# A change to a kernel

A Trainium2 kernel in raw Bass. Each change is traced through the code before it is run; then its result is given, and at the end why.

## The inputs

From the reference program:

~~~python
D_MODEL = 1024
BATCH = 1
SEQ = 512
DEPTH = 1
EPS = 1e-6
CONV_WIDTH = 4
N_BRANCHES = 3
GMLP_WIDTH = D_MODEL
GMLP_GROUPS = 8
GMLP_GROUP_DIM = GMLP_WIDTH // GMLP_GROUPS
GMLP_CHUNK = 128
LRU_WIDTH = D_MODEL
LRU_HEADS = 8
LRU_HEAD_DIM = LRU_WIDTH // LRU_HEADS
LRU_C = 8.0
SSD_WIDTH = D_MODEL
SSD_HEAD_DIM = 64
SSD_HEADS = SSD_WIDTH // SSD_HEAD_DIM
SSD_GROUPS = 4
SSD_HEADS_PER_GROUP = SSD_HEADS // SSD_GROUPS
SSD_STATE = 128
SSD_CHUNK = 128
SSD_CONV_DIM = SSD_WIDTH + 2 * SSD_GROUPS * SSD_STATE
MLP_HIDDEN = 4 * D_MODEL
GMLP_IN = 2 * GMLP_WIDTH
LRU_IN = 2 * LRU_WIDTH
SSD_IN = SSD_WIDTH + SSD_CONV_DIM + SSD_HEADS
GATE_IN = N_BRANCHES * D_MODEL
D_IN = GMLP_IN + LRU_IN + SSD_IN + GATE_IN
SPLIT_POINTS = (GMLP_IN,
                GMLP_IN + LRU_IN,
                GMLP_IN + LRU_IN + SSD_WIDTH,
                GMLP_IN + LRU_IN + SSD_WIDTH + SSD_CONV_DIM,
                GMLP_IN + LRU_IN + SSD_IN)
DEPTH_2 = 2
MEM_LEN = 256
D_FF = 2816
def setup_inputs(seed=0):
    out = dict(first_inputs(seed))
    for name, value in second_inputs(seed + 1).items():
        if name != "x":
            out[name + "_2"] = value
    return out
def setup_inputs(seed=0):
    import zlib
    import numpy as np
    out = dict(_drawn_inputs(seed))
    spreads = {}
    factors = {'lru_b_r': 5.982,
     'lru_b_i': 3.912,
     'ffn1_norm_2': 5.429,
     'mix_norm_2': 3.491,
     'conf_dw_b_2': 6.214,
     'conf_ln_g_2': 36.245,
     'conf_ln_b_2': 36.623,
     'xa_norm_2': 8.0,
     'mem_norm_2': 8.0,
     'ffn2_norm_2': 8.0,
     'final_norm_2': 32.283}
    for name, (base, spread) in spreads.items():
        noise = np.random.default_rng([zlib.crc32(name.encode()), seed]).standard_normal(out[name].shape)
        drawn = base * np.exp(spread * noise) if base else spread * noise
        out[name] = __import__('jax').numpy.asarray(drawn.astype(out[name].dtype))
    for name, factor in factors.items():
        out[name] = (out[name] * factor).astype(out[name].dtype)
    return out
~~~

## The kernel

This version passes the check below. Parts that the changes do not touch are left out, as marked.

~~~python
from contextlib import ExitStack
import numpy as np
import concourse.bass as bass
from concourse import mybir
P = 128
S = 512
D = 1024
KT = D // P
NB = S // P
MEM = 256
EPS = 1e-6
LN_EPS_2 = 1e-5
# ... lines 13 to 19 left out
IDX_SCALE = 0.0625
# ... lines 21 to 56 left out
P0, NPAIR, KTS = {}, {}, {}
_at = 0
for _name, _n, _k in PHASES:
    P0[_name], NPAIR[_name], KTS[_name] = _at, _n, _k
# ... lines 61 to 65 left out
BY_TOKEN = [P0[f"{_n}{_l}"] + _i for _n in ("vv",) for _l in range(2) for _i in range(NPAIR[f"{_n}{_l}"])]
# ... lines 67 to 92 left out
def loop_pairs(eng, name, body, unroll=False, peel=0):
# ... lines 94 to 109 left out
        self.sem, self.name, self.n = sem, name, 0
    def mark(self, *key):
        self.n += 1
        Signal.marks[self.name, key] = self.n
        return 1
    def at(self, *key):
        return Signal.marks.get((self.name, key), 1)
HALF = S // 2
BLOCKED = [f"down{_p}" for _p in range(3)] + [f"{_f}d{_l}{_i}" for _l in range(2) for _f in ("f1", "f2") for _i in range(2)]
BEFORE_BLOCKED = {PHASES[_i][0]: PHASES[_i + 1][0] for _i in range(len(PHASES) - 1) if PHASES[_i + 1][0] in BLOCKED}
A11, S1, S2, A12, S3, S4, A22 = range(7)
FIRST, MIX1, MIX2, SECOND, MIX3, THIRD, MIX4 = range(7)
D12, D12O, D32, D14 = range(4)
# ... lines 123 to 126 left out
def build_program(nc, A, out):
    names = [n for n, _, _ in PHASES]
    last_pair = TOTAL - 1
    with ExitStack() as ctx:
# ... lines 131 to 149 left out
        temps = sb("temps", [P, 6 * S])
        stat = sb("stat", [P, S])
# ... lines 152 to 155 left out
        arena = sb("arena", [P, size])
# ... lines 157 to 161 left out
        def at(off, *shape):
            n = int(np.prod(shape))
            assert off + n <= size, (off, shape, size)
            v = arena[:, off:off + n]
            if len(shape) == 1:
                return v
            dims = "abcd"[:len(shape)]
            return v.rearrange(f"p ({' '.join(dims)}) -> p {' '.join(dims)}", **dict(zip(dims[:-1], shape[:-1])))
# ... lines 170 to 185 left out
        norm_a, norm_v = signal("s_norm_act"), signal("s_norm_vector")
# ... lines 187 to 202 left out
        block_p = signal("s_block_product")
        sum_p = signal("s_weight_block_sum_pool")
        sum_v, op_a, op_v = signal("s_weight_block_sum"), signal("s_weight_block_hi"), signal("s_weight_block_lo")
        seed_a, gone_v = signal("s_bank_seeded"), signal("s_block_evacuated")
        mix_v, mix_a, mix_lo_v = signal("s_token_mix"), signal("s_token_mix_hi"), signal("s_token_mix_lo")
        T = S
# ... lines 209 to 235 left out
        c_gate = arena[:, 24 * T:32 * T]
# ... lines 237 to 241 left out
        head_row = [at((24 + i) * T, T) for i in range(2)]
        acs_rows = nc.dram_tensor("acs_rows", [16, S], F32, kind="Internal")
# ... lines 244 to 249 stand in the diff
        qi = arena[:, 14 * T:16 * T]
        ki = arena[:, 16 * T:17 * T]
        kw = arena[0:INDEX, 21 * T:22 * T]
        twofold = arena[0:64, 18 * T:18 * T + 2 * P].rearrange("p (a b) -> p a b", a=2)
# ... lines 254 to 275 left out
        def source(name, i):
            nk = KTS[name]
# ... lines 278 to 307 left out
            if name[0] == "f":
                layer, part = int(name[3]), int(name[4])
# ... lines 310 to 319 left out
            first = {"conv": 0, "q": 1280, "k": 1792, "vv": 2304, "qidx": 2816}
# ... lines 321 to 341 left out
        def raw_part(n, k):
            part = raw[:, n % 2, 4 * k:4 * k + 4, :] if n in BY_TOKEN else raw[:, n % 2, :, k * P:(k + 1) * P]
# ... lines 344 to 391 left out
            return name, i, k, P0[name] + i
        def kv_finished(i):
# ... lines 394 to 406 stand in the diff
            return w[:, s_ // 2, 4 * (s_ % 2):4 * (s_ % 2) + nk // 2, :]
        def mlp_mix(p):
            v = arena[:, (10 + 2 * (p % 2)) * T:(12 + 2 * (p % 2)) * T]
# ... lines 410 to 412 left out
        def last_mix(name):
            return mlp_mix(3) if name[0] == "d" else ffn_mix((P0[name] - 1) % 2)
# ... lines 415 to 506 left out
                        pe.wait_ge(conv_p.sem, conv_p.at("add", l, adds["conf", CONV_TAPS - 1, k]))
# ... lines 508 to 589 left out
        def _(pe):
# ... lines 591 to 629 left out
            def pair(name, i, n, q, first, second, width, ready=None, after=None):
                if not isinstance(n, int) or n >= 2:
                    pe.wait_ge(s_free, n - 1)
                for k, (hi, lo) in enumerate((first, second)):
# ... lines 634 to 636 left out
                    if after and isinstance(i, int):
                        after(i, k)
            xn, y = (xn_hi, xn_lo), (y_hi, y_lo)
            normed, branch = (n_hi, n_lo), (b_hi, b_lo)
            def gemm(name, first, second=None, width=S, unroll=False, ready=None, after=None):
# ... lines 642 to 648 stand in the diff
                    j, ins = 7 * i + m, None
                    w_h, w_l = slot(w_hi, j, nk), slot(w_lo, j, nk)
                    for p in tiles:
                        if i == 0 and m in (FIRST, SECOND, THIRD):
                            kt = 2 * p + (m != FIRST)
                            pe.wait_ge(s_yl, BASE[name][2] - (nk - 1 - kt))
                        elif i == 0:
                            pe.wait_ge(mix_lo_v.sem, mix_lo_v.at(name, p, {MIX1: D12, MIX2: D12O, MIX3: D32, MIX4: D14}[m]))
                        if m in (FIRST, SECOND, THIRD):
# ... lines 658 to 665 left out
                    if tiles[-1] == nk // 2 - 1 and m < MIX4:
                        ins.then_inc(block_p.sem, block_p.mark(name, i, m))
                    elif tiles[-1] == nk // 2 - 1:
                        ins.then_inc(s_mm, 2)
                for i in range(4):
# ... lines 671 to 675 left out
                    elif i:
                        pe.wait_ge(gone_v.sem, gone_v.at(name, i - 2, "x"))
                    x, y, z, extra = accumulators(name, i)
                    pe.wait_ge(op_v.sem, op_v.at(name, i, A11))
                    product(i, FIRST, x, every, True)
                    pe.wait_ge(op_v.sem, op_v.at(name, i, S1))
                    if i:
                        pe.wait_ge(gone_v.sem, gone_v.at(name, i - 1, "q22"))
                    product(i, MIX1, extra, every, True)
                    pe.wait_ge(op_v.sem, op_v.at(name, i, S2))
                    pe.wait_ge(seed_a.sem, seed_a.at(name, i, "y"))
                    if i:
                        product(i, MIX2, x, every, False)
                        pe.wait_ge(op_v.sem, op_v.at(name, i, A12))
                        product(i, SECOND, y, every, False)
                    else:
                        product(i, MIX2, x, every[:-1], False)
                        pe.wait_ge(op_v.sem, op_v.at(name, i, A12))
# ... lines 694 to 701 stand in the diff
                    pe.wait_ge(op_v.sem, op_v.at(name, i, S4))
                    product(i, THIRD, x, every, False)
# ... lines 704 to 711 stand in the diff
                pe.wait_ge(norm_v.sem, norm_v.at("summed", r, KT - 1))
                pe.matmul(bank[:, 0:n], ones, stat[:, 0:n], start=True, stop=True)\
# ... lines 714 to 719 left out
            def sums_after_first(r):
                return lambda i, k: norm_pe(r) if (i, k) == (0, 0) else None
            def y_ready(base, nk):
                def ready(k, kt):
                    if k == 0:
                        pe.wait_ge(s_yl, base - (nk - 1 - kt))
# ... lines 726 to 732 left out
            for j in range(KT):
                if j % 4 == 0:
                    pe.wait_ge(norm_v.sem, norm_v.at("xs", j // 4, 2))
                    pe.wait_ge(norm_a.sem, norm_a.at("xs", j // 4, 3))
# ... lines 737 to 873 left out
            def panel_of_gb(p):
                i, k = p // 2, p % 2
                n = P0["gb"] + i
                if p == 0:
                    pe.wait_ge(lru_v.sem, lru_v.at("lo", KT - 1))
# ... lines 879 to 887 left out
            def group_sums(g):
                bank = take(("zsum", g), (z_v, ("var", g)))
                for k in range(2):
                    pe.wait_ge(z_a.sem, z_a.at("square", g, k))
# ... lines 892 to 903 left out
            def both_sums(i, k):
                if (i, k) == (0, 0):
                    norm_pe(2)
                    bank = take(("norm", 4), (norm_v, ("var", 4)))
                    pe.wait_ge(norm_v.sem, norm_v.at("summed", 4, KT - 1))
                    pe.matmul(bank[:, :], ones, tmp(4), start=True, stop=True).then_inc(full.sem, full.mark("norm", 4))
            def memory(i, k):
                if (i, k) == (0, 0):
                    pe.wait_ge(s_mem, 16)
# ... lines 913 to 919 stand in the diff
                    pe.wait_ge(norm_a.sem, norm_a.at("gained", 3))
                    for t in range(NB):
# ... lines 922 to 976 left out
            for l in range(2):
                def ffn(f, r):
# ... lines 979 to 990 stand in the diff
                    return lambda i, k: between_panels(l, first_panel[name] + 2 * i + k)
# ... lines 992 to 995 left out
                for kt in range(KT):
                    pe.wait_ge(norm_v.sem, norm_v.at("lo", r + 1, kt))
                    for t, (a, b) in enumerate(((w_hi, hi), (w_hi, lo), (w_lo, hi))):
                        m = pe.matmul(G[2 * (n % 2) + 1][0:INDEX, :], a[:, 1, kt, 0:INDEX], b[:, kt * S:(kt + 1) * S],
                                      start=(kt == 0 and t == 0), stop=(kt == KT - 1 and t == 2))
# ... lines 1001 to 1026 left out
            pe.wait_ge(norm_v.sem, norm_v.at("summed", 14, KT - 1))
# ... lines 1028 to 1031 left out
            pe.wait_ge(norm_a.sem, norm_a.at("gained", KT - 1))
# ... lines 1033 to 1037 left out
        def ssd_act(act, link, after_panel_of_gb):
            for g in range(4):
# ... lines 1040 to 1044 left out
                def exponentials(r):
# ... lines 1046 to 1051 left out
                    part = slice(64 * (r % 2), 64 * (r % 2) + 64)
# ... lines 1053 to 1079 left out
                    act.wait_ge(conv_p.sem, conv_p.at("add", l, a - 4))
                ins = act.activation(tap_buffers[a % 4], src, ACT.Copy, scale=w)
            ins.then_inc(conv_a.sem, conv_a.mark("product", l, kind_, t, k))
        def mem_hi(act, l, j):
            act.activation(cut(normed_for(f"xk{l}")[0], j)[:, 0:MEM], cut(memn, j, MEM), ACT.Copy, scale=col("mem_norm_2", 8 * l + j))\
               .then_inc(norm_a.sem, norm_a.mark("mem_hi", l, j))
# ... lines 1086 to 1110 left out
                    act.wait_ge(conv_v.sem, conv_v.at("stat", l, 1))
# ... lines 1112 to 1189 left out
        def _(act):
            chain = [0]
            def link(ins):
                chain[0] += 1
                ins.then_inc(s_act, 1)
                act.wait_ge(s_act, chain[0])
# ... lines 1196 to 1210 left out
            def evacuate(name, store, unroll=False):
                def body(i, n, q, landed):
                    for k in range(2):
                        prep(n, q, landed, k)
                        if k == 0 and (not isinstance(n, int) or n >= 1):
                            act.wait_ge(s_free, n)
                        product(n, k)
                        ins = store(i, k, G[2 * q + k])
                        if k == 1:
                            ins.then_inc(s_free, 1)
                loop_pairs(act, name, body, unroll=unroll)
            def squared_relu(name, r=None):
                def body(i, n, q, landed):
                    def square(k):
# ... lines 1225 to 1229 left out
                    first = r is not None and isinstance(i, int) and i == 0
                    down = BEFORE_BLOCKED.get(name)
                    last = down and isinstance(i, int) and i == NPAIR[name] - 1
# ... lines 1233 to 1256 left out
            def swiglu(name, r=None, more=None):
                def body(i, n, q, landed):
                    down = BEFORE_BLOCKED.get(name)
                    last = down and i == NPAIR[name] - 1
                    if last:
                        operand_hi(down, 0, A11)
                        operand_hi(down, 0, S1)
                        mix_hi(down, i // 2, D12, ffn_mix(q))
                        act.wait_ge(s_ao, 2 * i + (BASE[name][0] + 1))
                        act.activation(tmp(q), tmp(q), ACT.Silu).then_inc(s_yh, 1)
                        operand_hi(down, 0, S2)
                        operand_hi(down, 0, A12)
                        seed(down, 0, "y")
                        mix_hi(down, i // 2, D12O, ffn_mix(q))
                        act.wait_ge(s_ao, 2 * i + (BASE[name][0] + 2))
                        act.activation(cut(inner_of(name)[0], i), tmp(2 + q), ACT.Copy).then_inc(s_yh, 1)
                        mix_hi(down, i // 2, D32, ffn_mix(q))
                        return
                    prep(n, q, landed, 0)
                    if name == "f1u00" and isinstance(i, int) and i == 0:
                        act.wait_ge(norm_v.sem, norm_v.at("var", 4))
                        act.activation(tmp(4), tmp(4), ACT.Sqrt).then_inc(norm_a.sem, norm_a.mark("std", 4))
                        root(2)
                    elif r is not None and isinstance(i, int) and i == 0:
                        root(r)
                    act.wait_ge(s_ao, 2 * i + (BASE[name][0] + 1))
                    act.activation(tmp(q), tmp(q), ACT.Silu).then_inc(s_yh, 1)
                    prep(n, q, landed, 1)
                    act.wait_ge(s_ao, 2 * i + (BASE[name][0] + 2))
                    act.activation(cut(inner_of(name)[0], i), tmp(2 + q), ACT.Copy).then_inc(s_yh, 1)
                    if down and i % 2:
                        for kind_ in (D12, D12O, D32, D14):
                            mix_hi(down, i // 2, kind_, ffn_mix(q))
                    if more:
                        more(i)
                loop_pairs(act, name, body, peel=0 if r is None else 2, unroll=name in BEFORE_BLOCKED or bool(more))
            def operand_hi(name, i, m):
                n, nk, j = P0[name] + i, KTS[name], 7 * i + m
                if m == A11:
                    act.wait_ge(s_load[n % 2], LANDED[n])
                elif m in (S1, S3):
                    act.wait_ge(sum_p.sem, sum_p.at(name, i, m))
                elif m in (S2, S4):
                    act.wait_ge(sum_v.sem, sum_v.at(name, i, m))
                if i == 0 and m < A12:
                    act.wait_ge(s_mm, 2 * n - (m != S2))
                elif m == A12:
                    act.wait_ge(s_mm, 2 * n)
                else:
                    act.wait_ge(block_p.sem, block_p.at(name, *((i, m - 4) if m > A12 else (i - 1, m + 3))))
                ins = act.activation(slot(w_hi, j, nk), operand(n, m, nk), ACT.Copy)
                if m == A22:
                    ins.then_inc(s_whi, 2)
                else:
                    ins.then_inc(op_a.sem, op_a.mark(name, i, m))
            def next_half_hi(name, x):
                n = P0[name] + 4
                k, half = x // 2, slice(4 * (x % 2), 4 * (x % 2) + 4)
                act.wait_ge(s_load[n % 2], LANDED[n])
                if x < 3:
                    act.wait_ge(block_p.sem, block_p.at(name, 3, SECOND + x))
# ... lines 1318 to 1327 left out
            def seed(name, i, which):
                x, y, z, _ = accumulators(name, i)
                act.wait_ge(block_p.sem, block_p.at(name, i, FIRST if which == "y" else MIX2))
                if which == "y" and i:
                    act.wait_ge(gone_v.sem, gone_v.at(name, i - 1, "y"))
                else:
# ... lines 1334 to 1360 stand in the diff
                    for k in range(2):
                        prep(n, q, landed, k)
                        if more:
                            more(i, k, n)
                loop_pairs(act, name, body, unroll=bool(more))
            def root(r, n=S):
                act.wait_ge(norm_v.sem, norm_v.at("var", r))
                act.activation(stat[:, 0:n], stat[:, 0:n], ACT.Sqrt).then_inc(norm_a.sem, norm_a.mark("std", r))
            def norm_tile(r, j, gain=None, g0=0):
                if gain:
                    act.activation(cut(norm_buffers(r)[0], j), cut(h, j), ACT.Copy, scale=col(gain, g0 + j))\
                       .then_inc(norm_a.sem, norm_a.mark("hi", r, j))
                if j >= 3:
                    act.wait_ge(norm_v.sem, norm_v.at("summed", r, j - 2))
                act.activation(tmp(j % 2) if j else stat[:, :], cut(h, j), ACT.Square)\
                   .then_inc(norm_a.sem, norm_a.mark("square", r, j))
            def follow(name, r, gain=None, g0=0, more_of=None):
                def more(i, k, n):
                    if k == 0:
                        act.wait_ge(norm_v.sem, norm_v.at("h", r, 2 * i))
                    else:
                        act.wait_ge(s_free, n + 1)
                    norm_tile(r, 2 * i + k, gain, g0)
                    if more_of:
                        more_of(2 * i + k)
                only_prep(name, more)
            def gained_square(j):
                if j >= 3:
                    act.wait_ge(norm_v.sem, norm_v.at("summed", 4, j - 2))
                act.activation(tmp(2 + j % 2) if j else tmp(4), cut(h, j), ACT.Square, scale=col("final_norm_g", j))\
                   .then_inc(norm_a.sem, norm_a.mark("square", 4, j))
            def gained(j):
                act.activation(cut(h_gained, j), cut(h, j), ACT.Copy, scale=col("final_norm_2", j))\
                   .then_inc(norm_a.sem, norm_a.mark("gained", j))
# ... lines 1395 to 1404 left out
            for t in (2, 3):
                act.wait_ge(s_x[t], 16)
                act.activation(temps[:, t % 2 * D:(t % 2 + 1) * D], x_in[:, t, :], ACT.Square, scale=1.0 / 32.0,
                               accum_out=x_sums[:, t:t + 1]).then_inc(norm_a.sem, norm_a.mark("square", 0, t))
            act.wait_ge(norm_v.sem, norm_v.at("var", 0))
            act.activation(x_sums, x_sums, ACT.Sqrt).then_inc(norm_a.sem, norm_a.mark("std", 0))
            act.wait_ge(norm_v.sem, norm_v.at("rstd", 0))
            for o in range(2):
                act.activation(xs[:, 3, o * S:(o + 1) * S], x_in[:, 3, o * S:(o + 1) * S], ACT.Copy, scale=x_rstd[:, 3:4])\
                   .then_inc(norm_a.sem, norm_a.mark("xs", o, 3))
# ... lines 1415 to 1417 left out
            for j in range(KT):
                act.wait_ge(full.sem, full.at("xs", j))
                act.activation(cut(n_hi, j), B[BANK.get(("xs", j), 0)][:, :], ACT.Copy, scale=col("norm_mix_g", j))\
                   .then_inc(norm_a.sem, norm_a.mark("hi", 0, j))
# ... lines 1422 to 1427 left out
            act.activation(dt_exp[0:16, :], dt_abs[0:16, :], ACT.Exp, scale=-1.0).then_inc(ssd_a.sem, ssd_a.mark("exp"))
# ... lines 1429 to 1531 left out
            def xbc_silu(j):
                act.wait_ge(xbc_v.sem, xbc_v.at("conv", j))
                if j == 8:
                    act.wait_ge(lru_v.sem, lru_v.at("lo", KT - 1))
# ... lines 1536 to 1556 left out
            def after_panel_of_gb(p):
# ... lines 1558 to 1560 left out
                if k == 0:
# ... lines 1562 to 1564 left out
                    act.activation(tmp(5), G[0][:, :], ACT.Tanh, bias=half_bias[:, i:i + 1], scale=0.5).then_inc(s_ao, 1)
            ssd_act(act, link, after_panel_of_gb)
            def group_squares(g):
                for k in range(2):
# ... lines 1569 to 1572 left out
                    act.activation(tmp(k), cut(xbc, 2 * g + k), ACT.Square).then_inc(z_a.sem, z_a.mark("square", g, k))
            def group_root(g):
                act.wait_ge(z_v.sem, z_v.at("var", g))
                act.activation(stat[:, :], stat[:, :], ACT.Sqrt).then_inc(z_a.sem, z_a.mark("std", g))
# ... lines 1577 to 1629 left out
            for p in range(4):
                squared_relu(f"up{p}", None if p else 1)
# ... lines 1632 to 1642 stand in the diff
                    c = i // 2 - 1
                    act.wait_ge(trig_v.sem, trig_v.at("angle", c))
                    act.activation(sincos[:, c, :], ang[2 + c], ACT.Sin).then_inc(trig_a.sem, trig_a.mark(c))
# ... lines 1646 to 1654 stand in the diff
                            follow(f"{f}d{l}{part}", 9, "ffn1_norm_2", 8)
                        else:
                            follow(f"{f}d{l}{part}", 14, more_of=gained)
                r = 4 + 5 * l
                ffn("f1", r)
                mix = [(name, i, k) for name in MIX for i in range(NPAIR[name + "0"]) for k in range(2)]
                for p, (name, i, k) in enumerate(mix):
# ... lines 1662 to 1693 left out
                    if p in index_heads:
                        b, heads = index_heads[p]
                        w = (b + 1) * P
                        for x in heads:
# ... lines 1698 to 1700 left out
                            act.activation(relus[x % 2][:, 0:w], B[BANK.get(("idx", l, b, x), 0)][:, 0:w], ACT.Relu,
                                           scale=IDX_SCALE).then_inc(dsa_a.sem, dsa_a.mark("idx", l, b, x))
# ... lines 1703 to 1716 left out
            act.activation(x_sums, x_sums, ACT.Sqrt).then_inc(norm_a.sem, norm_a.mark("std", 14))
# ... lines 1718 to 1722 left out
        def ssd_dve(dve, link, after_panel_of_gb):
# ... lines 1724 to 1728 left out
            def differences(g, r):
                hh = 4 * g + r
                before = ((hh - 2) // 4, (hh - 2) % 4)
                d = head_decay[r % 2]
                dve.wait_ge(ssd_a.sem, ssd_a.at("row", g, r))
                if hh >= 2:
                    dve.wait_ge(ssd_v.sem, ssd_v.at("m", *before))
# ... lines 1736 to 1836 left out
        def dsa_dve(dve, link, l, lo_of, prep_lo):
# ... lines 1838 to 1841 left out
                   .then_inc(conv_v.sem, conv_v.mark("stat", l, 0))
                dve.wait_ge(conv_v.sem, conv_v.at("stat", l, 0))
# ... lines 1844 to 1876 left out
            for i in range(-3, len(steps)):
                if i == square_step + 1:
                    dve.wait_ge(full.sem, full.at("cln", l, 1))
                    dve.tensor_scalar(stat[:, :], B[BANK.get(("cln", l, 1), 0)][:, :], 1.0 / 256, LN_EPS_2, ALU.mult, ALU.add)\
                       .then_inc(conv_v.sem, conv_v.mark("stat", l, 1))
# ... lines 1882 to 1904 left out
                if i == root_step + 1:
                    for k in range(2):
                        dve.tensor_tensor(cv[k], cv[k], stat[:, :], ALU.mult).then_inc(conv_v.sem, conv_v.mark("ln", l, k))
# ... lines 1908 to 1937 left out
        def _(dve):
            count = {"n": 0, "more": 0}
            def link(ins):
                count["n"] += 1
                ins.then_inc(s_dve, 1)
                dve.wait_ge(s_dve, count["more"] + count["n"])
            def chained(name, body, per_pair, unroll, peel=0, extra=0):
                base = count["n"]
                def wrapped(i, n, q, landed):
                    first = isinstance(i, int) and i == 0
# ... lines 1948 to 1968 left out
            def only_prep(name, extra=None):
# ... lines 1970 to 1974 left out
                loop_pairs(dve, name, body, unroll=bool(extra) or P0[name] < 2)
# ... lines 1976 to 1978 left out
                return dve.tensor_tensor(dst, value, hi.bitcast(F32), ALU.subtract)
            def operand_sum(name, i, m):
# ... lines 1981 to 1987 stand in the diff
            def operand_lo(name, i, m):
                n, nk, j = P0[name] + i, KTS[name], 7 * i + m
                if m == A22:
                    dve.wait_ge(s_whi, 2 * n + 2)
                else:
                    dve.wait_ge(op_a.sem, op_a.at(name, i, m))
                ins = lo_of(slot(w_lo, j, nk), operand(n, m, nk), slot(w_hi, j, nk))
                if m == A22:
                    ins.then_inc(s_wlo, 2)
                else:
                    ins.then_inc(op_v.sem, op_v.mark(name, i, m))
            def next_half_lo(name, x):
                n = P0[name] + 4
                k, half = x // 2, slice(4 * (x % 2), 4 * (x % 2) + 4)
                if x % 2:
                    dve.wait_ge(s_whi, 2 * n + k + 1)
                else:
                    dve.wait_ge(op_a.sem, op_a.at(name, "next", k))
                ins = lo_of(w_lo[:, k, half, :], raw[:, n % 2, half, k * P:(k + 1) * P], w_hi[:, k, half, :])
                if x % 2:
                    ins.then_inc(s_wlo, 1)
            def mix_value(name, p, kind_, values, even, odd):
                e1, e2, o1, o2 = even[:, 0:HALF], even[:, HALF:S], odd[:, 0:HALF], odd[:, HALF:S]
                if kind_ == D12:
                    ins = dve.tensor_tensor(values[kind_], e1, e2, ALU.subtract)
                elif kind_ == D32:
                    ins = dve.tensor_tensor(values[kind_], o2, e2, ALU.subtract)
                else:
                    before, o = (D12, o2) if kind_ == D12O else (D12O, o1)
                    dve.wait_ge(mix_v.sem, mix_v.at(name, p, before))
                    ins = dve.scalar_tensor_tensor(values[kind_], values[before], -1.0, o, ALU.mult, ALU.subtract)
                ins.then_inc(mix_v.sem, mix_v.mark(name, p, kind_))
# ... lines 2020 to 2031 stand in the diff
                for i in range(4):
                    x, y, z, extra = accumulators(name, i)
                    if i:
                        last_of(i - 1)
# ... lines 2036 to 2080 stand in the diff
                    operand_lo(name, 0, S2)
                if at_ == 3:
                    operand_lo(name, 0, A12)
            def last_tiles(name):
                q = (P0[name] - 1) % 2
                return (tmp(4), tmp(5)) if name[0] == "d" else (tmp(3 - q), tmp(2 + q))
            def residual(name, scale=1.0, more=None):
# ... lines 2088 to 2119 left out
            def norm_tile(r, j, gain=None, g0=0):
                if gain:
                    dve.wait_ge(norm_a.sem, norm_a.at("hi", r, j))
# ... lines 2123 to 2125 left out
                if j:
                    if j > 1:
                        dve.wait_ge(norm_v.sem, norm_v.at("summed", r, j - 1))
                    dve.wait_ge(norm_a.sem, norm_a.at("square", r, j))
# ... lines 2130 to 2135 left out
            def norm_rstd(r, n=S, dst=rstd):
                dve.wait_ge(norm_a.sem, norm_a.at("std", r))
                link(dve.reciprocal(dst[:, 0:n], stat[:, 0:n]))
            def squared_relu(name, r=None):
                def body(i, n, q, landed):
                    first = r is not None and isinstance(i, int) and i == 0
                    down = BEFORE_BLOCKED.get(name)
                    last = down and isinstance(i, int) and i == NPAIR[name] - 1
                    def low(k):
                        dve.wait_ge(s_yh, 2 * i + (BASE[name][1] + k + 1))
                        lo_of(cut(y_lo, 2 * i + k), tmp(4 + k), cut(y_hi, 2 * i + k)).then_inc(s_yl, 1)
                    if first:
# ... lines 2148 to 2154 stand in the diff
                        norm_rstd(r)
                        prep_lo(n, q, 1)
                    dve.wait_ge(s_free, n)
                    if not last:
                        dve.wait_ge(s_wlo, 2 * n + 3)
                    for k in range(2):
# ... lines 2161 to 2167 left out
                        ins = dve.tensor_tensor(tmp(4 + k), tmp(2 * q + k), tmp(2 * q + k), ALU.mult)
                        if last and k == 0:
# ... lines 2170 to 2177 stand in the diff
                    if last:
                        for kind_ in (D12O, D32):
                            mix_value(down, i, kind_, mlp_mix(i), tmp(4), tmp(5))
                        first_operands(down, 3)
                        mix_lo(down, i, D12O, mlp_mix(i))
                        low(1)
                        mix_lo(down, i, D32, mlp_mix(i))
                        return
                    if not first:
# ... lines 2187 to 2197 left out
            def swiglu(name, r=None, more=None):
                def body(i, n, q, landed):
                    first = r is not None and isinstance(i, int) and i == 0
# ... lines 2201 to 2205 left out
                    last = down and i == NPAIR[name] - 1
# ... lines 2207 to 2270 left out
            def gained_square(j):
                if j:
                    if j > 1:
                        dve.wait_ge(norm_v.sem, norm_v.at("summed", 4, j - 1))
                    dve.wait_ge(norm_a.sem, norm_a.at("square", 4, j))
# ... lines 2276 to 2319 left out
            dve.wait_ge(norm_a.sem, norm_a.at("square", 0, NB - 1))
# ... lines 2321 to 2603 left out
            for p in range(4):
                squared_relu(f"up{p}", None if p else 1)
# ... lines 2606 to 2627 stand in the diff
            def angles(i):
                if i == 0:
# ... lines 2630 to 2637 left out
                if i in (2, 4):
                    for part in TURN[1:]:
                        link(dve.scalar_tensor_tensor(ang[2 + c], ang[0], -part, ang[2 + c], ALU.mult, ALU.add))
                    link(dve.tensor_scalar(ang[2 + c], ang[2 + c], (1 - c) * np.pi / 2, PI, ALU.add, ALU.min))
                    dve.tensor_scalar(ang[2 + c], ang[2 + c], -PI, None, ALU.max).then_inc(trig_v.sem, trig_v.mark("angle", c))
# ... lines 2643 to 2653 stand in the diff
                            follow(f"{f}d{l}{part}", 0.5, 9, "ffn1_norm_2", 8)
                        else:
                            follow(f"{f}d{l}{part}", 0.5, 14)
                r = 4 + 5 * l
                ffn("f1", r)
# ... lines 2659 to 2663 left out
                for p, (name, i, k) in enumerate(mix):
# ... lines 2665 to 2668 left out
                    if p == 1:
# ... lines 2670 to 2674 left out
                        dve.wait_ge(norm_a.sem, norm_a.at("std", r + 1))
                        dve.reciprocal(rstd[:, :], stat[:, :]).then_inc(rope_v.sem, rope_v.mark("rstd", l))
# ... lines 2677 to 2750 left out
            dve.wait_ge(norm_a.sem, norm_a.at("std", 14))
# ... lines 2752 to 2762 left out
        def _(pool):
# ... lines 2764 to 2781 left out
                    pool.wait_ge(ssd_v.sem, ssd_v.at("seg", (hh - 2) // 4, (hh - 2) % 4))
                pool.dma_start(head_row[hh % 2], acs_rows[hh:hh + 1, :].to_broadcast([P, S])).then_inc(s_row[hh % 2], 16)
# ... lines 2784 to 2802 stand in the diff
                    if t > 1:
                        pool.wait_ge(conv_p.sem, conv_p.at("add", l, adds[kind_, t - 1, k]))
                    for x in range(2):
                        part = slice(x * S // 2, (x + 1) * S // 2)
                        ins = pool.tensor_tensor(acc[:, part], acc[:, part], tap_buffers[a % 4][:, part], ALU.add)
                    ins.then_inc(conv_p.sem, conv_p.mark("add", l, a))
                    if (kind_, t, k) == ("short", 2, 1):
                        for x in range(2):
# ... lines 2811 to 2817 stand in the diff
    ones = np.ones((P, P), np.float32)
    causal = (i[None, :] >= i[:, None]).astype(np.float32)
# ... lines 2820 to 2851 left out
~~~

## The check

Each version is built for the chip and then run in the instruction-level simulator with its race detector on. The run must end, and the outputs must be finite and agree with the reference within bounds. A version can fail by a data race, a semaphore race, a deadlock, NaN or inf, wrong values, a read of memory that it has not written, or a refusal by the build. The simulator fills memory that was never written with NaN and refuses most reads of bytes that still belong to an earlier tile.

## Change 1, to the kernel above

~~~diff
--- before.py
+++ after.py
@@ -244,6 +244,7 @@
         memn = arena[:, 0:8 * MEM]
         sincos = at(4 * T, 2, T)
         mem_in = at(6 * T, 2, D)
+        mem_squares = arena[:, 6 * T:10 * T]
         mem_t = arena[:, 10 * T:14 * T]
         ang = [at((14 + i) * T, T) for i in range(5)]
         qkv = arena[:, 6 * T:14 * T]
@@ -394,13 +395,13 @@
             if i % 2 or not -2 <= i <= 30 or i == kv_pause[1]:
                 return None
             return (i + 2) // 2 if i < kv_pause[0] else i // 2
-        sum_1 = arena[:, 19 * T:20 * T]
+        block_sums = {S1: arena[:, 19 * T:20 * T], S2: arena[:, 14 * T:15 * T], S4: arena[:, 15 * T:16 * T]}
         def quarter(n, rows, cols, nk):
             return raw[:, n % 2, rows:nk:2, cols * P:(cols + 1) * P]
         def operand(n, m, nk):
-            if m in (S1,):
-                return sum_1[:, 0:nk // 2 * P].rearrange("p (k c) -> p k c", c=P)
-            rows, cols = {A11: (0, 0), S2: (0, 0), S3: (0, 1), A12: (1, 0), S4: (1, 0), A22: (1, 1)}[m]
+            if m in block_sums:
+                return block_sums[m][:, 0:nk // 2 * P].rearrange("p (k c) -> p k c", c=P)
+            rows, cols = {A11: (0, 0), S3: (0, 1), A12: (1, 0), A22: (1, 1)}[m]
             return quarter(n, rows, cols, nk)
         def slot(w, j, nk):
             s_ = j % 4
@@ -642,7 +643,7 @@
                 loop_pairs(pe, name,
                            lambda i, n, q, landed: pair(name, i, n, q, first, second or first, width, ready, after),
                            unroll=unroll or P0[name] < 2, peel=2 if ready else 0)
-            def blocks(name, after=None):
+            def blocks(name):
                 nk, (hi, lo) = KTS[name], inner_of(name)
                 late = (P0[name] - 1) % 2
                 def product(i, m, bank, tiles, start):
@@ -694,8 +695,6 @@
                         product(i, SECOND, y, every[:-2], False)
                         product(i, MIX2, x, every[-1:], False)
                         product(i, SECOND, y, every[-2:], False)
-                    if after:
-                        after(i, 0)
                     pe.wait_ge(op_v.sem, op_v.at(name, i, S3))
                     pe.wait_ge(seed_a.sem, seed_a.at(name, i, "z"))
                     product(i, MIX3, z, every, False)
@@ -704,8 +703,6 @@
                     pe.wait_ge(s_wlo, 2 * n + 2)
                     pe.wait_ge(gone_v.sem, gone_v.at(name, i, "z"))
                     product(i, MIX4, z, every, False)
-                    if after:
-                        after(i, 1)
                 pe.wait_ge(gone_v.sem, gone_v.at(name, 3, "q22"))
             def norm_pe(r, n=S, among=None):
                 bank = take(("norm", r), (norm_v, ("var", r)), among)
@@ -913,7 +910,7 @@
                     for j in range(0, KT, 2):
                         turn(("mem", j), [mem_in[:, t, (j + d) * P:(j + d + 1) * P] for d in range(2) for t in range(2)],
                              (turn_v, ("mem", j)))
-                if (i, k) == (2, 0):
+                if (i, k) == (3, 0):
                     norm_pe(3, MEM)
             def out_first_half(i, k):
                 if (i, k) == (2, 1):
@@ -979,12 +976,13 @@
                     for part in range(3):
                         first, last = (f, l, part) == ("f1", 0, 0), (f, l, part) == ("f2", 1, 2)
                         gemm(f"{f}u{l}{part}", normed_for(f"{f}u{l}{part}"), ready=None if part else by_tile(norm_v, ("lo", 2 if first else r)),
-                             after=None if part else both_sums if first else sums_after_first(r))
+                             after=memory if (f, l, part) == ("f1", 0, 1) else None if part else both_sums if first else sums_after_first(r),
+                             unroll=(f, l, part) == ("f1", 0, 1))
                         if part < 2:
-                            blocks(f"{f}d{l}{part}", memory if first else None)
+                            blocks(f"{f}d{l}{part}")
                             continue
                         gemm(f"{f}d{l}{part}", inner_of(f"{f}d{l}{part}"), ready=y_ready(BASE[f"{f}d{l}{part}"][2], FFN_PARTS[part]),
-                             after=memory if first else out_first_half if last else None, unroll=first or last)
+                             after=out_first_half if last else None, unroll=last)
                 r = 4 + 5 * l
                 ffn("f1", r)
                 def between(name):
@@ -1334,27 +1332,24 @@
                     act.wait_ge(s_free, P0[name] + i)
                 act.activation((y if which == "y" else z)[:, 0:HALF], x[:, 0:HALF], ACT.Copy)\
                    .then_inc(seed_a.sem, seed_a.mark(name, i, which))
-            def blocks(name, more=None):
+            def blocks(name):
                 for i in range(4):
-                    n = P0[name] + i
                     if i:
                         operand_hi(name, i, A12)
                         seed(name, i, "y")
                     operand_hi(name, i, S3)
+                    if i:
+                        operand_hi(name, i, S4)
+                    seed(name, i, "z")
                     if i == 0:
+                        operand_hi(name, i, S4)
                         mix_hi(name, KTS[name] // 2 - 1, D14, last_mix(name))
-                    operand_hi(name, i, S4)
-                    seed(name, i, "z")
                     operand_hi(name, i, A22)
                     for x in range(3):
                         if i < 3:
                             operand_hi(name, i + 1, (A11, S1, S2)[x])
                         else:
                             next_half_hi(name, x)
-                        if x == 1 and more:
-                            more(i, 0, n)
-                    if more:
-                        more(i, 1, n)
                 next_half_hi(name, 3)
             def only_prep(name, more=None):
                 def body(i, n, q, landed):
@@ -1632,11 +1627,11 @@
                 if p < 3:
                     blocks(f"down{p}")
             follow("down3", 2, "both_gains", 0, gained_square)
-            def memory(i, k, n):
-                if (i, k) == (1, 0):
+            def memory(i):
+                if i == 1:
                     act.wait_ge(turn_v.sem, turn_v.at("mem", 6))
-                    act.activation(temps[:, 0:KT * MEM], mem_t, ACT.Square).then_inc(norm_a.sem, norm_a.mark("square", 3))
-                if (i, k) == (2, 0):
+                    act.activation(mem_squares, mem_t, ACT.Square).then_inc(norm_a.sem, norm_a.mark("square", 3))
+                if i == 4:
                     root(3, MEM)
             def sines(i):
                 if i in (2, 4):
@@ -1646,9 +1641,9 @@
             for l in range(2):
                 def ffn(f, r):
                     for part in range(3):
-                        swiglu(f"{f}u{l}{part}", None if part else r, sines if (f, l, part) == ("f1", 0, 2) else None)
+                        swiglu(f"{f}u{l}{part}", None if part else r, {1: memory, 2: sines}.get(part) if (f, l) == ("f1", 0) else None)
                         if part < 2:
-                            blocks(f"{f}d{l}{part}", memory if (f, l, part) == ("f1", 0, 0) else None)
+                            blocks(f"{f}d{l}{part}")
                         elif (f, l) == ("f1", 0) or f == "f1":
                             follow(f"{f}d{l}{part}", r + 1, "mix_norm_2", 8 * l)
                         elif l == 0:
@@ -1981,7 +1976,7 @@
                 n, nk = P0[name] + i, KTS[name]
                 a, b = {S2: (quarter(n, 0, 0, nk), operand(n, S1, nk)), S4: (quarter(n, 1, 0, nk), operand(n, S2, nk))}[m]
                 if m == S2:
-                    dve.wait_ge(sum_p.sem, sum_p.at(name, i, S3))
+                    dve.wait_ge(sum_p.sem, sum_p.at(name, i, S1))
                 else:
                     dve.wait_ge(sum_v.sem, sum_v.at(name, i, S2))
                 dve.tensor_tensor(operand(n, m, nk), a, b, ALU.add).then_inc(sum_v.sem, sum_v.mark(name, i, m))
@@ -2020,12 +2015,23 @@
             def mix_lo(name, p, kind_, values):
                 dve.wait_ge(mix_a.sem, mix_a.at(name, p, kind_))
                 lo_of(m_lo[:, p, kind_, :], values[kind_], m_hi[:, p, kind_, :]).then_inc(mix_lo_v.sem, mix_lo_v.mark(name, p, kind_))
-            def blocks(name, scale, more=None):
+            def blocks(name, scale):
                 def evacuate(i, bank, panel_, tokens, sign, after):
                     dst = cut(h, 2 * i + panel_)[:, tokens * HALF:(tokens + 1) * HALF]
                     if after:
                         dve.wait_ge(gone_v.sem, gone_v.at(name, i, after))
                     return dve.scalar_tensor_tensor(dst, bank[:, 0:HALF], sign * scale, dst, ALU.mult, ALU.add)
+                def next_sum(name, i, m):
+                    if i < 3:
+                        operand_sum(name, i + 1, m)
+                def next_lo(name, i, x):
+                    if i < 3:
+                        operand_lo(name, i + 1, (A11, S1, S2)[x])
+                    else:
+                        next_half_lo(name, x)
+                def evacuate_y(i, y):
+                    dve.wait_ge(block_p.sem, block_p.at(name, i, SECOND))
+                    evacuate(i, y, 0, 0, 1.0, None).then_inc(gone_v.sem, gone_v.mark(name, i, "y"))
                 def last_of(i):
                     dve.wait_ge(s_mm, 2 * (P0[name] + i) + 2)
                     evacuate(i, accumulators(name, i)[2], 1, 0, -1.0, None).then_inc(s_free, 1)
@@ -2036,45 +2042,37 @@
                         operand_lo(name, i, A12)
                         operand_sum(name, i, S4)
                     operand_lo(name, i, S3)
-                    if i == 0:
-                        operand_sum(name, 0, S4)
-                        mix_value(name, KTS[name] // 2 - 1, D14, last_mix(name), *last_tiles(name))
                     dve.wait_ge(block_p.sem, block_p.at(name, i, MIX1))
                     evacuate(i, extra, 0, 1, 1.0, None).then_inc(gone_v.sem, gone_v.mark(name, i, "q12"))
+                    if i == 0:
+                        mix_value(name, KTS[name] // 2 - 1, D14, last_mix(name), *last_tiles(name))
                     operand_lo(name, i, S4)
                     evacuate(i, extra, 1, 1, -1.0, None).then_inc(gone_v.sem, gone_v.mark(name, i, "q22"))
                     operand_lo(name, i, A22)
+                    if i:
+                        evacuate_y(i, y)
+                        next_lo(name, i, 0)
+                        next_sum(name, i, S2)
+                    dve.wait_ge(block_p.sem, block_p.at(name, i, MIX3))
+                    evacuate(i, z, 1, 1, -1.0, "q22").then_inc(gone_v.sem, gone_v.mark(name, i, "z"))
                     if i == 0:
                         mix_lo(name, KTS[name] // 2 - 1, D14, last_mix(name))
-                    dve.wait_ge(block_p.sem, block_p.at(name, i, SECOND))
-                    evacuate(i, y, 0, 0, 1.0, None).then_inc(gone_v.sem, gone_v.mark(name, i, "y"))
-                    if i < 3:
-                        operand_lo(name, i + 1, A11)
-                        operand_sum(name, i + 1, S2)
+                        next_lo(name, i, 0)
+                        evacuate_y(i, y)
+                        next_lo(name, i, 1)
+                        next_sum(name, i, S2)
                     else:
-                        next_half_lo(name, 0)
-                    dve.wait_ge(block_p.sem, block_p.at(name, i, MIX3))
-                    evacuate(i, z, 1, 1, -1.0, "q22").then_inc(gone_v.sem, gone_v.mark(name, i, "z"))
-                    if more:
-                        more(i, 0)
-                    if i < 3:
-                        operand_lo(name, i + 1, S1)
-                    else:
-                        next_half_lo(name, 1)
+                        next_lo(name, i, 1)
                     dve.wait_ge(block_p.sem, block_p.at(name, i, THIRD))
                     evacuate(i, x, 0, 1, 1.0, "q12").then_inc(gone_v.sem, gone_v.mark(name, i, "x"))
-                    if i < 3:
-                        operand_lo(name, i + 1, S2)
-                    else:
-                        next_half_lo(name, 2)
-                    if more:
-                        more(i, 1)
+                    next_lo(name, i, 2)
                 last_of(3)
                 next_half_lo(name, 3)
             def first_operands(name, at_):
                 if at_ == 0:
+                    for m in (S2, S4):
+                        operand_sum(name, 0, m)
                     operand_lo(name, 0, A11)
-                    operand_sum(name, 0, S2)
                 if at_ == 1:
                     operand_lo(name, 0, S1)
                 if at_ == 2:
@@ -2148,7 +2146,6 @@
                         norm_var(r)
                     if last:
                         first_operands(down, 0)
-                        first_operands(down, 1)
                     else:
                         prep_lo(n, q, 0)
                     if first:
@@ -2170,8 +2167,9 @@
                             ins.then_inc(mix_v.sem, mix_v.mark(down, "even"))
                             dve.wait_ge(mix_v.sem, mix_v.at(down, "even"))
                             mix_value(down, i, D12, mlp_mix(i), tmp(4), tmp(5))
+                            low(0)
                             mix_lo(down, i, D12, mlp_mix(i))
-                            low(0)
+                            first_operands(down, 1)
                         elif last:
                             first_operands(down, 2)
                     squares(ins)
@@ -2606,22 +2604,22 @@
                 if p < 3:
                     blocks(f"down{p}", 1.0)
             follow("down3", 1.0, 2, "both_gains", 0, gained_square)
-            def memory(i, k):
-                if (i, k) == (0, 1):
+            def memory(i):
+                if i == 0:
                     for j in range(0, KT, 2):
                         dve.wait_ge(full.sem, full.at("mem", j))
                         dve.tensor_copy(mem_t[:, j * MEM:(j + 2) * MEM], B[BANK.get(("mem", j), 0)][:, :])\
                            .then_inc(turn_v.sem, turn_v.mark("mem", j))
-                if (i, k) == (1, 1):
+                if i == 2:
                     dve.wait_ge(turn_v.sem, turn_v.at("mem", 6))
                     dve.wait_ge(norm_a.sem, norm_a.at("square", 3))
                     for half in (4 * MEM, 2 * MEM):
-                        link(dve.tensor_tensor(temps[:, 0:half], temps[:, 0:half], temps[:, half:2 * half], ALU.add))
-                    dve.tensor_tensor(stat[:, 0:MEM], temps[:, 0:MEM], temps[:, MEM:2 * MEM], ALU.add)\
+                        link(dve.tensor_tensor(mem_squares[:, 0:half], mem_squares[:, 0:half], mem_squares[:, half:2 * half], ALU.add))
+                    dve.tensor_tensor(stat[:, 0:MEM], mem_squares[:, 0:MEM], mem_squares[:, MEM:2 * MEM], ALU.add)\
                        .then_inc(norm_v.sem, norm_v.mark("summed", 3, KT - 1))
-                if (i, k) == (2, 0):
+                if i == 3:
                     norm_var(3, MEM)
-                if (i, k) == (2, 1):
+                if i == 5:
                     norm_rstd(3, MEM, mem_rstd)
                     link(dve.tensor_tensor(memn.rearrange("p (j m) -> p j m", j=KT), mem_t.rearrange("p (j m) -> p j m", j=KT),
                                            mem_rstd[:, None, :].to_broadcast([P, KT, MEM]), ALU.mult))
@@ -2643,11 +2641,11 @@
             for l in range(2):
                 def ffn(f, r):
                     for part in range(3):
-                        swiglu(f"{f}u{l}{part}", None if part else r, angles if (f, l, part) == ("f1", 0, 2) else None)
+                        swiglu(f"{f}u{l}{part}", None if part else r, {1: memory, 2: angles}.get(part) if (f, l) == ("f1", 0) else None)
                         if (f, l, part) == ("f1", 0, 0):
                             dve.wait_ge(norm_v.sem, norm_v.at("xn", 2, KT - 1))
                         if part < 2:
-                            blocks(f"{f}d{l}{part}", 0.5, memory if (f, l, part) == ("f1", 0, 0) else None)
+                            blocks(f"{f}d{l}{part}", 0.5)
                         elif f == "f1":
                             follow(f"{f}d{l}{part}", 0.5, r + 1, "mix_norm_2", 8 * l)
                         elif l == 0:
@@ -2784,19 +2782,20 @@
             pool.wait_ge(s_mm, 2 * P0["up0"] + 2)
             pool.dma_start(mem_in[:, :, :], A["mem_2"][0].rearrange("(t p) d -> p t d", p=P)).then_inc(s_mem, 16)
             pool.dma_start(ang[4].bitcast(I32), A["positions_2"].to_broadcast([P, S])).then_inc(s_pos, 16)
-            def block_sums(names_):
+            def first_sums(names_):
                 for name in names_:
                     for i in range(4):
                         n, nk = P0[name] + i, KTS[name]
                         if (name, i) != (BLOCKED[0], 0):
                             before = (name, i - 1) if i else (BLOCKED[BLOCKED.index(name) - 1], 3)
                             pool.wait_ge(op_v.sem, op_v.at(*before, S1))
+                            pool.wait_ge(sum_v.sem, sum_v.at(*before, S2))
                         pool.wait_ge(s_load[n % 2], LANDED[n])
                         for m, a, b in ((S1, quarter(n, 0, 1, nk), quarter(n, 1, 1, nk)), (S3, quarter(n, 0, 1, nk), quarter(n, 0, 0, nk))):
                             pool.tensor_tensor(operand(n, m, nk), a, b, ALU.add).then_inc(sum_p.sem, sum_p.mark(name, i, m))
-            block_sums(BLOCKED[0:3])
+            first_sums(BLOCKED[0:3])
             for l in range(2):
-                block_sums([f"f1d{l}{part}" for part in range(2)])
+                first_sums([f"f1d{l}{part}" for part in range(2)])
                 for (kind_, t, k), a in adds.items():
                     acc = cv[k] if kind_ == "conf" else tmp(2 + k)
                     pool.wait_ge(conv_a.sem, conv_a.at("product", l, kind_, t, k))
@@ -2811,7 +2810,7 @@
                             pool.wait_ge(conv_p.sem, conv_p.at("add", l, adds["short", 2, x]))
                             pool.tensor_tensor(tmp(2 + x), tmp(2 + x), bg[x], ALU.mult)\
                                 .then_inc(conv_p.sem, conv_p.mark("short", l, x))
-                block_sums([f"f2d{l}{part}" for part in range(2)])
+                first_sums([f"f2d{l}{part}" for part in range(2)])
 def constants():
     i = np.arange(P)
     ident = np.eye(P, dtype=np.float32)
~~~

### Trace

1. Hunks in order.
   - `mem_squares` is added at arena 6T..10T.
   - `sum_1` becomes `block_sums`: S1 at 19T, S2 at 14T, S4 at 15T. S2 and S4 no longer overwrite raw quarters.
   - PE `blocks` loses `after`. `memory` moves to `gemm("f1u01")` with `unroll`, and `norm_pe(3, MEM)` moves from (2,0) to (3,0).
   - ACT `blocks` reorders S4, seed z and D14. ACT `memory(i)` hangs on `swiglu` part 1.
   - DVE `operand_sum` S2 waits for sum_p S1 instead of S3. DVE `blocks` is reordered; `first_operands(0)` makes S2 and S4; `first_operands(1)` moves behind `mix_lo` D12.
   - DVE `memory(i)` moves to `swiglu`.
   - Pool `block_sums` is renamed `first_sums` and adds a wait on sum_v S2.

2. Names. `block_sums` is now a dict in `build_program`. The Pool function and its three printed calls are all renamed, so no call reaches the dict. No printed use of `sum_1` survives.

3. Values of the sums. S1 = q(0,1)+q(1,1) on Pool. S2 = q(0,0)+S1 and S4 = q(1,0)+S2 on DVE. The formulas are as before; only the destinations moved. Pool's S3 overwrites q(0,1) with q(0,1)+q(0,0). Does S2 now race with it? S2 reads q(0,0), which S3 only reads, and S1, which is complete when sum_p S1 is reached. S2 no longer writes q(0,0), so dropping the S3 wait removes a hazard that no longer exists. S4 no longer writes q(1,0), so A12 need not precede it. Landing of raw reaches S2 through Pool's `s_load` wait.

4. Reuse of the S1 tile. Pool's S1 for block i+1 overwrites 19T. Its readers for block i are ACT hi, DVE lo and now DVE's S2 sum, which may come after S1 lo.
   - In block 0 of the DVE loop, `next_lo(name, i, 1)` precedes `next_sum(name, i, S2)`, so op_v S1 alone would leave S2's read open.
   - The added `pool.wait_ge(sum_v.sem, sum_v.at(*before, S2))` closes it, across phases too, because `before` is (previous name, 3).

5. Reuse of S2 and S4. S2 for block i+1 is written by DVE after lo A22 of block i, or after lo S1 of block 1 when i=0. ACT's read of the old S2 was awaited by lo S2 (op_a S2), which came earlier on DVE: `first_operands(2)` for block 0, and the end of block i-1 otherwise. S4 for block i is written at the start of block i; lo S4 of block i-1 waited for ACT's hi. Block 0's S4 in `first_operands(0)` follows the previous phase's block 3 entirely. Closed.

6. Deadlock, block 0.
   - ACT: hi S3 (sum_p S3, FIRST), seed z (MIX2, s_free P0), hi S4 (sum_v S4, made in the preceding phase; MIX1), mix D14, hi A22 (MIX2), then next A11 (SECOND), S1 (MIX3), S2 (THIRD).
   - DVE: lo S3, MIX1, q12, D14 value, lo S4, q22, lo A22, MIX3, z, lo D14, next A11, y, next S1, next S2 sum, THIRD, x, lo S2.
   - PE's MIX2 needs A12 and D12O, both given before `blocks`. MIX3 needs S3 and seed z. THIRD needs S4 lo. MIX4 needs gone z, A22 lo and D14 lo. D14's value precedes lo S4 on DVE, so ACT's mix D14 between S4 and A22 is fed. No cycle.

7. Deadlock, blocks 1..3. For block 2: ACT A12 (s_mm 2n), seed y (gone y of block 1), S3, S4, seed z, A22. DVE: `last_of(1)`, A12 lo, S4 sum, S3 lo, MIX1, q12, S4 lo, q22, A22 lo, SECOND, y, A11 lo of block 3, S2 sum of block 3. ACT's S4 waits for DVE's S4 sum, which needs only A12 hi before it. S2 of block 3 needs Pool's S1, which needs op_v S1 and sum_v S2 of block 2, both issued during block 1. In block 3 `next_lo` goes to `next_half_lo` with x = 0, 1, 2, matching ACT's x = 0, 1, 2, then 3 on both. Free of a cycle.

8. Bank order. For i=0, gone z now comes before gone y, so PE's wait on z no longer implies y. Does PE touch y early? y of block 1 is seeded only after `gone_v.at(name, i - 1, "y")`, and SECOND follows that seed; MIX1 of block 1 waits for q22 itself. For i=3 y still precedes z. Seed z reads x after MIX2; THIRD's write to x follows MIX3, which waited for seed z. `accumulators` itself and the first-branch wait at lines 671 to 675 are left out.

9. `squared_relu` last pair. `first_operands(0)`, then D12 value, `low(0)`, lo D12, S1 lo, and S2 lo at k=1. `low(0)` needs ACT's y_hi, lo D12 needs ACT's D12, S1 lo needs ACT's S1. Printed ACT operand waits are on s_mm, sum_p, sum_v and block_p, never op_v, so ACT's operands do not wait for S1 lo directly. ACT's own sequence there is left out.

10. `memory`, trips.
    - PE after(0,0) turns mem 0..6; DVE more(0) evacuates them into `mem_t`. after(0,0) precedes pair 0's k=1 product, so the four turns must not wait on their own evacuation. The removed arrangement had the same need, four banks before DVE's (0,1); `take` is not printed.
    - ACT more(1) squares into `mem_squares`, over `mem_in`; it waits for turn_v mem 6, which followed PE's last read.
    - DVE more(2) adds; PE (3,0) sums; DVE more(3) var; ACT more(4) root; DVE more(5) rstd and `memn`. Each wait points to an earlier trip.

11. Early return. ACT's last pair returns before `more(i)`. The largest index is 5, so part 1 needs at least seven pairs. D_FF is 22 tiles of 128, and `slot` gives a blocked operand at most four rows, so nk is at most 8; parts of 8, 8 and 6 fit, but `FFN_PARTS` is not printed.

12. Memory of `memory`. The squares leave `temps`, which swiglu uses (tmp(q), tmp(2+q)); 8·256 = 2048 = 4T fits 6T..10T exactly. `mem_t` at 10T..14T is now live beside `ffn_mix` writes in f1u01. Where `ffn_mix` and `mem_rstd` lie is left out, as is how DVE swiglu counts `link` calls from `more`. `stat` is idle in f1u01 because its r is None.

13. Arena 14T..16T against `ang`: `angles` runs in f1u02 on DVE after f1d01's lo S4, which waited for ACT. `ang[4]` at 18T and S1 at 19T are apart from the new tiles. `qi` at 14T..16T is used in the mixing phases between f1d and f2d; its last reader is not printed.

14. Weighing. No printed line produces a fault. The riskiest new access is DVE's S2 sum reading S1 after S1 lo, closed by Pool's added sum_v wait. Residual risk lies in the unseen place of `ffn_mix` and `mem_rstd`, which would show as a race, and in the DVE link count. The forecast is a pass.

Verdict before the run: it passes the check (chance of passing: 73 in 100).

### Result

The version passed the check. It also gave the right result on a Trainium2 chip.

## Why change 1 passed

A near version failed with a data race:

~~~text
RaceCondition: Single-core race (core 0)
WRITE(arena) without proper synchronization with prior op READ(arena) which is DVE instruction #727, but this WRITE is only synchronized with DVE instructions through #726.
Prior Instruction I-26561 : DVE TensorTensor wait:S[s_weight_block_sum_pool]>=3 out=[dt.float32@arena_set+7168:[[18952, 128], [1, 512]]] in=[dt.float32@raw_set:[[4096, 128], [512, 4], [1, 128]], dt.float32@arena_set+9728:[[18952, 128], [1, 512]]] op=AluOpType.add  update:S[s_weight_block_sum]++1
[cut]
~~~

From that version to this one:

~~~diff
--- before.py
+++ after.py
@@ -2790,4 +2790,5 @@
                             before = (name, i - 1) if i else (BLOCKED[BLOCKED.index(name) - 1], 3)
                             pool.wait_ge(op_v.sem, op_v.at(*before, S1))
+                            pool.wait_ge(sum_v.sem, sum_v.at(*before, S2))
                         pool.wait_ge(s_load[n % 2], LANDED[n])
                         for m, a, b in ((S1, quarter(n, 0, 1, nk), quarter(n, 1, 1, nk)), (S3, quarter(n, 0, 1, nk), quarter(n, 0, 0, nk))):
~~~

The easiest place to break is `block_sums[S1]`, arena elements from 19T (9728). For blocks 1 to 3 Pool may write it after `op_v` of the block before.

In the passing kernel DVE ran `operand_sum(name, i + 1, S2)`, which also reads S1, before `operand_lo(name, i + 1, S1)`, so that increment covered both reads. The change reverses them for `i == 0`: `next_lo(name, i, 1)`, then `next_sum(name, i, S2)`. The low part's increment then says nothing of the later sum.

The added `pool.wait_ge(sum_v.sem, sum_v.at(*before, S2))` closes this.

The near version lacks only that line. Its message names DVE #727, an add reading raw and arena 9728 into arena 7168 (14T) behind `s_weight_block_sum_pool` at 3. Each block increments that semaphore twice, so 3 is S1 of block 1 of `down0`: the S2 sum. "Only synchronized ... through #726" fits the low part just before it. The cut message does not name the writer; it is likely Pool's S1 for block 2.

The deciding rule, that a wait covers DVE only up to the instruction whose increment it awaits, comes from the message; the order of the two instructions comes from the code. This version also gave the right result on a chip; no run of the near version there is shown.

The trace in hindsight. Step 4 decided it: `next_lo` before `next_sum` in block 0, and Pool's added wait.

False or unsupported by recount:
- Step 9: "Printed ACT operand waits are on s_mm, sum_p, sum_v and block_p". `operand_hi` also waits on `s_load` for A11. "Never op_v" holds.
- Step 10: "Each wait points to an earlier trip". DVE's `i == 0` waits for `full` "mem" from PE's trip 0, the same trip.
- Step 11: "The largest index is 5, so part 1 needs at least seven pairs". The printed early return is ACT's, whose largest index is 4, so six; DVE's is left out, so seven is unsupported rather than shown false.

Steps 8 to 13 left doubts on unprinted lines. In the simulator the pass settles the places of `ffn_mix` and `mem_rstd`, the link count, and the `take` banks.

To carry over. When a change moves one of two reads of a shared tile behind the read whose increment frees that tile, check that the overwriting engine also waits for the moved read, in each branch of the loop.
